# A change to a kernel

A Trainium2 kernel in raw Bass. Each change is traced through the code before it is run; then its result is given, and at the end why.

## The inputs

From the reference program:

~~~python
D_MODEL = 1024
BATCH = 1
SEQ = 256
DEPTH = 2
HEAD_DIM = 64
BLOCK = 128
A_HEADS = 8
A_KV_HEADS = 2
WINDOW = 128
B_HEADS = 8
FOX_BIAS_INIT = 3.0
C_HEADS = 8
IDX_HEADS = 4
IDX_DIM = 64
DSA_TOPK_MAX = 256
D_HEADS = 8
MLA_Q_RANK = 256
MLA_KV_RANK = 128
MLA_NOPE = 64
MLA_ROPE = 32
MLA_V = 64
ROPE_THETA = 10000.0
N_EXPERTS = 16
N_GROUPS = 4
EXPERTS_PER_GROUP = N_EXPERTS // N_GROUPS
TOPK_GROUPS = 1
TOPK_EXPERTS = 2
D_FF_EXPERT = 512
LN_EPS = 1e-5
RMS_EPS = 1e-6
ALPHA = (2 * DEPTH) ** 0.25
BETA = (8 * DEPTH) ** -0.25
N_EVEN = (DEPTH + 1) // 2
N_ODD = DEPTH // 2
MIX_WIDTH = A_HEADS * HEAD_DIM + B_HEADS * HEAD_DIM
EVEN_SIZES = (A_HEADS * HEAD_DIM, A_KV_HEADS * HEAD_DIM, A_KV_HEADS * HEAD_DIM,
              B_HEADS * HEAD_DIM, B_HEADS * HEAD_DIM, B_HEADS * HEAD_DIM, B_HEADS)
EVEN_VALUE_SLOTS = (2, 5)
ODD_VALUE_SLOTS = (2,)
N_SUB = 3
HALF_STEP = 0.5
D_FF = 2816
CONV_WIDTH = 4
EPS = 1e-6
LRU_WIDTH = D_MODEL
LRU_HEADS = 8
LRU_C = 8.0
def setup_inputs(seed=0):
    out = dict(first_inputs(seed))
    for name, value in second_inputs(seed + 1).items():
        if name != "x":
            out[name + "_2"] = value
    return out
def setup_inputs(seed=0):
    import zlib
    import numpy as np
    out = dict(_drawn_inputs(seed))
    spreads = {}
    factors = {'even_b_f': 40.008,
     'even_sinks': 2.713,
     'odd_q_norm': 8.0,
     'odd_kv_norm': 8.0,
     'lru_ba_2': 8.0,
     'lru_bx_2': 8.0,
     'ssd_conv_b_2': 3.327,
     'ssd_d_2': 3.231,
     'mlstm_conv_b_2': 2.97,
     'mlstm_norm_g_2': 2.886,
     'mlstm_skip_2': 4.309}
    for name, (base, spread) in spreads.items():
        noise = np.random.default_rng([zlib.crc32(name.encode()), seed]).standard_normal(out[name].shape)
        drawn = base * np.exp(spread * noise) if base else spread * noise
        out[name] = jnp.asarray(drawn.astype(out[name].dtype))
    for name, factor in factors.items():
        out[name] = (out[name] * factor).astype(out[name].dtype)
    return out
~~~

## The kernel

This version passes the check below. Parts that the changes do not touch are left out, as marked.

~~~python
from contextlib import ExitStack
import numpy as np
import concourse.bass as bass
from concourse import mybir
ALU = mybir.AluOpType
ACT = mybir.ActivationFunctionType
F32 = mybir.dt.float32
F32R = mybir.dt.float32r
AX = mybir.AxisListType
P = 128
T = 256
TT = T // P
D = 1024
KD = D // P
HD = 64
MW = P + T
# ... lines 17 to 54 left out
EVEN_IN, ODD_IN, HYB_IN = 2312, 1380, 4624
PW = 768
PC = 256
EVEN_SPANS = [(0, 256), (256, 1024), (1024, 1792), (1792, 2304)]
HYB_SPANS = [(1024, 1792), (1792, 2560), (4096, 4624), (2560, 3328), (3328, 4096), (0, 768), (768, 1024)]
C_ID, C_NEGW, C_NEGC, C_CAUS, C_TRIT, C_BD, C_COS, C_SIN, C_TIE, C_QSC, NCONST = np.cumsum(
# ... lines 61 to 69 left out
        self.pieces, self.used, self.n_proj, self.before = [], [], 0, None
# ... lines 71 to 73 left out
        self.kind, self.h, self.scale, self.at, self.q, self.k, self.v = kind, h, scale, at, q, k, v
# ... lines 75 to 145 left out
        r.n_proj = len(r.pieces)
# ... lines 147 to 209 left out
    for r, after in zip(work, work[1:]):
        after.before = r
    for r, after in zip(plan, plan[1:]):
        r.scaled_by_pool = r.kind in ("even", "moe", "odd") and after.kind in ("even", "moe", "odd")
    return items, plan, v2
def program(nc, a, out):
    items, plan, v2_end = make_plan(a)
    with ExitStack() as ctx:
        sems = {}
        def S(name):
            if name not in sems:
                sems[name] = ctx.enter_context(nc.semaphore(name))
            return sems[name]
        def sb(name, shape, dt=F32):
# ... lines 224 to 226 left out
        XN = sb("XN", [P, TT, D])
        XT = sb("XT", [P, KD, T])
        ROWB = sb("ROWB", [P, 2, D])
        CON = sb("CON", [P, NCONST])
        COL = sb("COL", [P, ROW_TILES * P])
        MOD = sb("MOD", [P, 2, 72])
# ... lines 233 to 244 left out
        ST = sb("ST", [P, 192])
        NAR = 16192
        WGH, WGL = (sb(n, [P, 2, 2 * KD * P], F32R) for n in ("WGH", "WGL"))
# ... lines 248 to 250 left out
        with nc.sbuf_tensor("AR", [P, NAR], F32) as AR:
# ... lines 252 to 260 left out
        PS = ctx.enter_context(nc.psum_tensor("PS", [P, 8, 512], F32))
        PSY = PS[:, 0:4, :].rearrange("p (t h) n -> p t (h n)", t=TT)
        ID = CON[:, C_ID:C_ID + P]
# ... lines 264 to 278 left out
            def c(self, ins):
                self.n += 1
                ins.then_inc(S(self.name), 1)
                self.e.wait_ge(S(self.name), self.n)
# ... lines 283 to 287 left out
        LG = carve(A0 + 1024, 2, MW)
        PB = carve(A0 + 1024 + 2 * MW, 2, MW)
# ... lines 290 to 300 left out
        TMO = carve(0, TT, ODD_IN)
# ... lines 302 to 305 left out
        SELM = carve(A1 + 5120, MW)
        SCR = carve(A1 + 5120 + MW, MW)
        TMPS = carve(A1 + 5120 + 2 * MW, MW)
        CQT = carve(A1 + 6272, 3, T)
        WUKV = carve(A1 + 6272 + 768, 1024)
# ... lines 311 to 344 left out
        GA = carve(0, 8, T)
        XL = carve(2048, 8, T)
        ZH = carve(4096, 8, T)
        XBC = carve(6144, 12, T)
        RAW = carve(9216, 2, T + 3)
# ... lines 350 to 360 left out
        ACD = carve(11784 + 4096, 64)
# ... lines 362 to 488 left out
        def _(sp):
# ... lines 490 to 505 left out
            def experts(r):
# ... lines 507 to 510 left out
                for p, (i, what, h) in enumerate(MOE_PIECES):
# ... lines 512 to 525 left out
                    raw, _, _ = expert_piece(r, p)
# ... lines 527 to 552 left out
            for t in range(TT):
                sp.wait_ge(S("final"), t + 1)
                sp.dma_start(out[0][t * P:(t + 1) * P, :], XN[:, t, :]).then_inc(S("stored"), 16)
# ... lines 556 to 558 left out
        def _(pool):
            def ld(dst, src, name):
                pool.dma_start(dst, src, allow_slow_non_contiguous=True).then_inc(S(name), 16)
# ... lines 562 to 617 left out
            for n, r in enumerate(plan):
# ... lines 619 to 668 left out
                if r.name == "mlstm":
# ... lines 670 to 672 left out
                    for h in range(4):
# ... lines 674 to 677 left out
                        for dst, w in zip(BDS[h], (0, 2)):
                            for j in range(4):
                                ins = nc.gpsimd.tensor_tensor(
                                    dst[:, j, :].rearrange("p (n o) -> p n o", o=4),
                                    bc(WQKV[:, w, 4 * h + j, :].unsqueeze(1), (P, 32, 4)),
                                    CON[:, C_BD:C_BD + 128].rearrange("p (n o) -> p n o", o=4), ALU.mult)
# ... lines 684 to 691 left out
        def _(pe):
            mm = nc.tensor.matmul
            def columns():
                pe.wait_ge(S("con_load"), 16)
                pe.wait_ge(S("rows_load"), 16 * N_ROWS[0])
                for t in range(ROW_TILES):
                    m = min(P, NROWS - t * P)
                    nc.tensor.transpose(PS[:, 4 + t, 0:m], ROWS_IN[0:m, t * P:(t + 1) * P], ID[0:m, 0:m])\
                      .then_inc(S("cols_ps"), 1)
            def trn(u, src):
                if u == 0:
                    pe.wait_ge(S("con_load"), 16)
                for t in range(TT):
                    pe.wait_ge(S(f"xn{t}"), u + 1)
                    for j in range(4):
                        for i in range(2):
                            ins = nc.tensor.transpose(PS[:, 4 + j, i * T + t * P:i * T + (t + 1) * P],
# ... lines 709 to 714 stand in the diff
            def out_piece(r, p, k0, split):
                pe.wait_ge(S("piece_lo"), r.pb + p + 1)
                pe.wait_ge(S("x_low"), split + k0 // 2 + 1)
                _, hi, lo = piece(r, p)
                last = p == len(r.pieces) - 1
                by_k = [(k, t) for k in range(2) for t in range(TT)]
                for k, t in sorted(by_k, key=lambda x: x[1]) if last else by_k:
                    if last and k == 0 and t == 1:
                        ins.then_inc(S("y0"), 1)
                    for q, (x_, w_) in enumerate(((XTH, hi), (XTH, lo), (XTL, hi))):
# ... lines 725 to 729 left out
            def project(r, evac):
                for p in range(r.n_proj):
                    w, i, c0 = r.pieces[p][3], p // 3, PC * (p % 3)
# ... lines 733 to 738 left out
                    if c0 == 0 and i >= 2:
                        pe.wait_ge(S(evac), i - 1)
                    pe.wait_ge(S("piece_lo"), r.pb + p + 1)
                    _, hi, lo = piece(r, p)
                    for t in range(TT):
                        for k in range(KD):
                            if p == 0 and t == 0 and k % 2 == 0:
                                pe.wait_ge(S("x_low"), r.sb + k // 2 + 1)
                            for q, (x_, w_) in enumerate(((XTH, hi), (XTH, lo), (XTL, hi))):
                                ins = mm(PS[:, 4 * (i % 2) + 2 * t + c0 // 512, c0 % 512:c0 % 512 + w],
# ... lines 749 to 751 left out
            def project_tile(r, f, banks):
# ... lines 753 to 758 left out
                _, hi, lo = piece(r, p)
                for k in range(KD):
                    if f == 0 and k % 2 == 0:
                        pe.wait_ge(S("x_low"), r.sb + k // 2 + 1)
                    for q, (w_, x_) in enumerate(((hi, XTH), (hi, XTL), (lo, XTH))):
# ... lines 764 to 766 left out
            def attention(r, units):
                groups = GROUPS[r.name]
                first = {i: g for g, (_, i) in enumerate(groups)}
                def transposed(g):
# ... lines 771 to 774 left out
                    for t in range(TT):
# ... lines 776 to 788 left out
                        else:
                            h = i - 8
                            ins = nc.tensor.transpose(q_, TMO[:, t, HD * h:HD * h + P], ID)
                            if i == 8:
                                ins = nc.tensor.transpose(k_[0:HD, :], TMO[:, t, 512:576], ID)
                    ins.then_inc(S("qk_ps"), 1)
                def scores(i):
# ... lines 796 to 801 left out
                    for t, (c0, c1) in enumerate(BLK):
                        ins = mm(PS[:, 2 + b, c0:c1], w.q[:, t * P:(t + 1) * P], w.k[:, 0:c1 - c0],
                                 start=True, stop=True)
                    ins.then_inc(S("scores"), 1)
                def probs(i):
# ... lines 807 to 810 left out
                    for c in range(3):
                        ins = nc.tensor.transpose(PS[:, 4 + b, c * P:(c + 1) * P], PB[:, b, c * P:(c + 1) * P], ID)
# ... lines 813 to 838 left out
            def even(r):
                trn(r.u, X)
                pe.wait_ge(S("xt"), 8 * (r.u + 1))
                project(r, "tm_even")
                pe.wait_ge(S("cols"), ROW_TILES)
                pe.wait_ge(S("tm_even"), 3)
                attention(r, units_of("even"))
                trn(r.u + 1, XN)
                pe.wait_ge(S("xt"), 8 * (r.u + 2))
                out_rows(r)
            def odd(r):
# ... lines 850 to 887 stand in the diff
                out_rows(r)
            def hidden_layer(r, beside):
                turn = MOD_TURNS.get(r.name)
                def gate_up(j):
                    pe.wait_ge(S("lo_gu"), r.cb + j + 1)
                    if j >= 2:
                        pe.wait_ge(S("hidden"), r.cb + j - 1)
                    b = j % 2
                    for m in range(2):
                        for k in range(KD):
                            if j == 0 and m == 0 and k % 2 == 0:
                                pe.wait_ge(S("x_low"), r.sb + k // 2 + 1)
                            w = slice((m * KD + k) * P, (m * KD + k + 1) * P)
                            for q, (w_, x_) in enumerate(((WGH, XTH), (WGH, XTL), (WGL, XTH))):
# ... lines 902 to 943 left out
            def mod_sums(turn, dst):
# ... lines 945 to 1220 left out
            def hyb(r):
# ... lines 1222 to 1260 left out
                def spread(h):
# ... lines 1262 to 1270 left out
                    mm(PS[:, b, T:MW], one, AC[:, P:T], start=False, stop=True).then_inc(S("spread"), 1)
# ... lines 1272 to 1303 left out
            def mlstm(r):
# ... lines 1305 to 1333 left out
                def scores(h):
# ... lines 1335 to 1356 left out
                    mm(PS[:, 4, T:MW], one, MR[0:4, 1, P:T], start=False, stop=True).then_inc(S("mspread"), 1)
# ... lines 1358 to 1363 left out
                def values(h):
                    pe.wait_ge(S("pm"), h + 1)
                    pe.wait_ge(S("v2"), 2 * (h + 1))
                    for t in range(TT):
                        for s in range(t + 1):
                            c0 = s * T if t == s else P
                            ins = mm(PS[:, 4, MW + t:MW + t + 1], PM[:, c0:c0 + P], ONES[:, 0:1],
                                     start=s == 0, stop=s == t)
                    for t in range(TT):
                        for s in range(t + 1):
                            c0 = s * T if t == s else P
# ... lines 1375 to 1404 left out
        EPSC, SD, RSTD, SSQ = ST[:, 28:30], ST[:, 30:32], ST[:, 32:34], ST[:, 34:36]
        NM = ST[:, 36:40].rearrange("p (b t) -> p b t", b=2)
        SM = ST[:, 40:44].rearrange("p (b t) -> p b t", b=2)
        ES = ST[:, 44:48].rearrange("p (b t) -> p b t", b=2)
        RC = ST[:, 48:52].rearrange("p (b t) -> p b t", b=2)
        SSQ4 = ST[:, 52:56]
        CACT = ST[:, 56:64]
        NSINK = ST[:, 64:72]
        WI = ST[:, 72:80].rearrange("p (t h) -> p t h", t=TT)
        SD4, RS4 = ST[:, 84:88], ST[:, 88:92]
# ... lines 1415 to 1425 left out
        def _(act):
# ... lines 1427 to 1430 left out
            def root_of_variance(eps):
                count["var"] += 1
                act.wait_ge(S("var"), count["var"])
                f(SD, MV[:, :, 1], ACT.Sqrt, bias=eps).then_inc(S("sd"), 1)
            def norm_roots(r):
                for t in range(TT):
                    count["var"] += 1
                    act.wait_ge(S("var"), count["var"])
                    f(SD[:, t:t + 1], MV[:, t, 1:2], ACT.Sqrt, bias=EPSC[:, 0:1]).then_inc(S("sd"), 1)
                    if t == 0 and r.scaled_by_pool:
                        act.wait_ge(S("norm_in"), r.ln + 1)
                        f(X[:, 0, :], X[:, 0, :], ACT.Identity, scale=RSTD[:, 0:1], bias=NMR0).then_inc(S("xn0"), 1)
            def root_of_squares():
                f(ST[0:1, 94:95], EPSC[0:1, 1:2], ACT.Sqrt)
                for t in range(TT):
# ... lines 1446 to 1450 left out
                    f(SD[:, t:t + 1], SSQ[:, t:t + 1], ACT.Sqrt, bias=EPSC[:, 1:2]).then_inc(S("sd"), 1)
            def softplus_exp(e, a_):
                count["sp"] += 1
                act.wait_ge(S("sp_a"), count["sp"])
                f(e, a_, ACT.Exp, scale=-1.0).then_inc(S("sp_e"), 1)
            def trn_out(r, u, mod=False, norm=False):
                for k in range(KD):
                    act.wait_ge(S("xt_ps"), 4 * u + k // 2 + 1)
                    src = PS[:, 4 + k // 2, (k % 2) * T:(k % 2 + 1) * T]
                    if mod:
                        i = r.layer * 3 + r.sub
                        f(XT[:, k, :], src, ACT.Identity, scale=MODA[:, i, k:k + 1],
                          bias=MOD[:, r.layer, r.sub * 24 + k:r.sub * 24 + k + 1]).then_inc(S("xt"), 1)
# ... lines 1464 to 1467 left out
                    else:
                        f(XT[:, k, :], src, ACT.Copy).then_inc(S("xt"), 1)
            def squares(r):
                root_of_squares()
            def high(r, p):
                if p >= len(r.pieces):
                    return
                n = r.pieces[p][0]
                act.wait_ge(S(f"w_land{n % SLOTS}"), LANDS[n])
                if r.quarter and p < r.n_proj + 2:
                    if r.frees[p] is not None:
                        act.wait_ge(S("w_used"), r.used[r.frees[p]])
                    elif r.quarter[p] is not None:
                        act.wait_ge(S("gate_up"), r.cb - 1 + r.quarter[p] // 2)
                elif p >= 2:
                    act.wait_ge(S("w_used"), r.used[p - 2])
                elif r.before and r.before.kind == "moe":
                    act.wait_ge(S("m_used"), N_PIECE * (r.before.me + 1) - 2)
                elif r.cb:
                    act.wait_ge(S("gate_up"), r.cb - 1 + (p + len(r.pieces)) % 2)
                raw, hi, _ = piece(r, p)
                f(hi, raw, ACT.Copy).then_inc(S("piece_hi"), 1)
# ... lines 1490 to 1498 left out
            def gate_row_out(r):
                act.wait_ge(S("row_ps"), r.v2 + 1)
                f(ROWB[:, 0, :], PS[:, 6:8, :].rearrange("p j n -> p (j n)"), ACT.Copy).then_inc(S("row"), 1)
            def attention(r, units):
                n = len(units)
                first = {i: g for g, (_, i) in enumerate(GROUPS[r.name])}
                def copies(g):
# ... lines 1506 to 1509 left out
                    if kind == "window":
                        if i >= 4:
                            act.wait_ge(S("scores"), r.ub + i - 2)
                        f(w.q, q_, ACT.Copy, scale=CON[:, C_QSC + i // 2:C_QSC + i // 2 + 1]).then_inc(S("qk"), 1)
                        if i % 4 == 0:
                            for m in range(2):
                                f(KZ[HD * m:HD * m + HD, i // 2 + m, :], k_[0:HD, :], ACT.Copy).then_inc(S("qk"), 1)
                    elif kind == "fox":
                        if i >= 12:
                            act.wait_ge(S("scores"), r.ub + i - 2)
                        for m in range(2):
                            rows = slice(HD * m, HD * m + HD)
                            f(units[i + m].q[0:HD, :], q_[rows, :], ACT.Copy, scale=w.scale).then_inc(S("qk"), 1)
                            f(units[i + m].k[0:HD, :], k_[rows, :], ACT.Copy).then_inc(S("qk"), 1)
                    elif kind == "mla":
                        if i >= 2:
                            act.wait_ge(S("scores"), r.ub + i - 1)
                        f(w.q[0:96, :], q_[0:96, :], ACT.Copy, scale=w.scale).then_inc(S("qk"), 1)
                        f(w.k[0:96, :], k_[0:96, :], ACT.Copy).then_inc(S("qk"), 1)
                    else:
                        act.wait_ge(S("scores"), r.ub + (7 if i == 8 else 8 if i == 10 else i - 2))
                        f(w.q, q_, ACT.Copy, scale=CON[:, C_QSC + (i - 8) // 2:C_QSC + (i - 8) // 2 + 1])\
                            .then_inc(S("qk"), 1)
                        if i == 8:
                            for m in range(2):
                                f(KZO[HD * m:HD * m + HD, m, :], k_[0:HD, :], ACT.Copy).then_inc(S("qk"), 1)
                for i in range(n + 2):
                    if i in first:
                        copies(first[i])
                    if i >= 2:
# ... lines 1540 to 1543 left out
                        f(PT[:, b, :], PS[:, 4 + b, 0:MW], ACT.Copy).then_inc(S("pt"), 1)
                    if 1 <= i <= n:
# ... lines 1546 to 1548 left out
                        if w.kind == "window":
                            act.wait_ge(S("logits"), 2 * (u + 1))
                            c(f(ES[:, b, :], NM[:, b, :], ACT.Exp, bias=SINK[:, w.h:w.h + 1]))
                        for t, (c0, c1) in enumerate(BLK):
                            act.wait_ge(S("logits"), 2 * u + t + 1)
                            f(PB[:, b, c0:c1], LG[:, b, c0:c1], ACT.Exp, scale=-1.0, bias=NM[:, b, t:t + 1],
                              accum_out=SM[:, b, t:t + 1]).then_inc(S("p"), 1)
            def even(r):
                trn_out(r, r.u)
                prepare(r)
                act.dma_start(CON[:, P:NCONST], a["const"][:, P:NCONST]).then_inc(S("con_load"), 16)
                for i in range(3):
                    for p in range(3 * i, 3 * i + 3 if i < 2 else 8):
                        high(r, p + 2)
                    act.wait_ge(S("w_used"), r.used[3 * i + 2])
                    f(TM[:, :, PW * i:PW * (i + 1)],
                      PS[:, 4 * (i % 2):4 * (i % 2) + 4, :].rearrange("p (t h) n -> p t (h n)", t=TT)[:, :, 0:PW],
                      ACT.Copy).then_inc(S("tm_even"), 1)
# ... lines 1567 to 1570 left out
                high(r, r.n_proj + 1)
                trn_out(r, r.u + 1)
                for p in range(r.n_proj, len(r.pieces)):
                    high(r, p + 2)
                expert_high(AFTER[r.name], 0)
                f(ST[0:1, 94:95], EPSC[0:1, 1:2], ACT.Sqrt)
                norm_roots(r)
            def odd(r):
                trn_out(r, r.u, norm=True)
                for i, w in enumerate((PW, ODD_IN - PW)):
                    for p in range(3 * i, 3 * i + 3 - i):
                        high(r, p + 2)
                    act.wait_ge(S("w_used"), r.used[3 * i + 2])
# ... lines 1584 to 1611 stand in the diff
                    high(r, p + 2)
                expert_high(AFTER[r.name], 0)
                f(ST[0:1, 94:95], EPSC[0:1, 1:2], ACT.Sqrt)
                norm_roots(r)
            def mod_load(r, m):
                if m >= TURN * (3 if r.kind == "moe" else 4):
                    return
                q = TURN * MOD_TURNS[r.name] + m
                turn, k = q // TURN, q % TURN
                if q >= 2:
                    act.wait_ge(S("mod_acc"), q - 1)
                src = a["ada_w_2"][turn // 9, k * P:(k + 1) * P, AW * (turn % 9):AW * (turn % 9 + 1)]
                act.dma_start(ADW[:, q % 2, :], src).then_inc(S(f"mod_land{q % 2}"), 16)
            def expert_high(r, p):
# ... lines 1626 to 1633 left out
                elif r.before:
                    act.wait_ge(S("w_used"), r.before.used[p - 2])
                raw, hi, _ = expert_piece(r, p)
                f(hi, raw, ACT.Copy).then_inc(S("m_hi"), 1)
            def split_high(r, j, gate_up):
                s, b = (r.n + j // CH) % SLOTS, j % 2
                gu, dn = raw_slot(r, j)
                if gate_up:
# ... lines 1642 to 1644 left out
                    elif r.before and r.before.kind == "moe":
                        act.wait_ge(S("m_used"), N_PIECE * (r.before.me + 1) - 2)
                    elif r.before and r.before.items:
                        act.wait_ge(S("gate_up"), r.cb + j - 1)
                    elif r.before:
                        act.wait_ge(S("w_used"), r.before.used[j - 2])
                    f(WGH[:, b, :].rearrange("p (k f) -> p k f", f=P), gu, ACT.Copy).then_inc(S("hi_gu"), 1)
                else:
# ... lines 1653 to 1655 left out
                    f(WDH[:, b, :], dn, ACT.Copy).then_inc(S("hi_dn"), 1)
# ... lines 1657 to 1686 left out
            def moe(r):
# ... lines 1688 to 1701 left out
                def hidden_high(i, t=0):
                    u = unit(i, t)
                    act.wait_ge(S("m_tr"), units + u + 1)
                    f(HTH[:, u % 2, :], PS[:, 4 + t, :], ACT.Copy).then_inc(S("m_unit"), 1)
                def picked_high(i):
                    x0 = (i % 2) * P
                    act.wait_ge(S("m_xg"), picks + pair(i)[-1] - DENSE + 1)
                    if i >= PACK:
                        src, hi, _ = packed_pair(i)
                        f(hi, src, ACT.Copy).then_inc(S("m_xgh"), 2)
# ... lines 1712 to 1723 left out
                def sums_high_last():
# ... lines 1725 to 1728 left out
                    f(YH[:, 0:512], PS[:, 6, :], ACT.Copy, scale=gate).then_inc(S("m_yh"), 1)
                    act.wait_ge(S("m_used"), base + N_PIECE)
                    f(YH[:, 512:1024], PS[:, 7, :], ACT.Copy, scale=gate).then_inc(S("m_yh"), 1)
                def taken(i, m):
                    act.wait_ge(S("m_used"), base + PIECE_AT[i, "gate" if m else "up", 1] + 1)
                    f(UE[:, m, :], PS[:, 5 - m, :], ACT.Copy).then_inc(S("m_unit"), 1)
# ... lines 1735 to 1737 left out
                def packed_high(i):
                    act.wait_ge(S("m_h"), units + unit(i) + 1)
                    f(HTH[:, i % 2, :].rearrange("p (c s) -> p c s", s=P)[:, :, 0:64],
                      HT.rearrange("p (c s) -> p c s", s=64), ACT.Copy).then_inc(S("m_unit"), 1)
# ... lines 1742 to 1753 left out
                f(TRI[:, :], TRI_IN, ACT.Copy).then_inc(S("m_prep"), 1)
# ... lines 1755 to 1828 left out
            def tap(r, f_, raw, banks, dst, w, b, n, i):
# ... lines 1830 to 1832 left out
                f(raw, PS[:, f_ % banks, 0:T], ACT.Copy).then_inc(S("tile_out"), 1)
            def tile_out(r, f_, dst, banks):
                act.wait_ge(S("w_used"), r.wb + f_ + 1)
                f(dst, PS[:, f_ % banks, 0:T], ACT.Copy).then_inc(S("tile_out"), 1)
            def hyb(r):
# ... lines 1838 to 1842 left out
                for f_, k in enumerate(HYB_TILES):
# ... lines 1844 to 1847 left out
                    if k < 8:
                        dst = GA[:, k, :]
                    elif 16 <= k < 24:
                        dst = ZH[:, k - 16, :]
                    elif k < 36:
                        dst = RAW[:, k % 2, 3:]
# ... lines 1854 to 1860 left out
                    elif k == 36:
                        act.wait_ge(S("w_used"), r.wb + f_ + 1)
                        act.wait_ge(S("small_load"), 16 * N_SMALL)
                        f(SPH[4], PS[0:16, f_ % 6, 0:T], ACT.Identity, bias=BF[0:16, 1:2]).then_inc(S("tile_out"), 1)
# ... lines 1865 to 1876 left out
                    if f_ == LRU_AT + 12:
                        act.wait_ge(S("lru_one"), 1)
                        f(RG, RG, ACT.Sqrt).then_inc(S("lru_root"), 1)
# ... lines 1880 to 1890 left out
                for h in range(16):
# ... lines 1892 to 1894 left out
                    for t, (c0, c1) in enumerate(((0, T), (T, MW))):
                        f(EH[:, h % 2, c0:c1], PS[:, 4 + h % 2, c0:c1], ACT.Exp,
                          bias=ACD[:, 16 * t + h:16 * t + h + 1]).then_inc(S("eh"), 1)
# ... lines 1898 to 1904 left out
                f(H2_RS[:, 0, :], H2_RS[:, 0, :], ACT.Sqrt).then_inc(S("sd"), 1)
                high(r, r.n_proj + 5)
                act.wait_ge(S("sq_out"), 2)
                f(H2_RS[:, 1, :], H2_RS[:, 1, :], ACT.Sqrt).then_inc(S("sd"), 1)
# ... lines 1909 to 1911 left out
            def lru_gates(i):
                act.wait_ge(S("lru_ps"), i + 1)
                b = 6 + i % 2
                f(RG[:, i, :], PS[:, b, 0:T], ACT.Sigmoid, bias=col("lru_ba_2", i)).then_inc(S("lru_gates"), 1)
                f(IG[:, i, :], PS[:, b, T:2 * T], ACT.Sigmoid, bias=col("lru_bx_2", i)).then_inc(S("lru_gates"), 1)
            def lru_decay(i):
                act.wait_ge(S("hyb_made"), 2)
                act.wait_ge(S("lru_gates"), 2 * i + 8)
                for m in range(i, i + 4):
                    f(H1[:, m, :], RG[:, m, :], ACT.Exp, scale=NSPL[:, m:m + 1])
                    f(RG[:, m, :], RG[:, m, :], ACT.Tanh, scale=SPL[:, m:m + 1]).then_inc(S("lru_at"), 1)
                act.wait_ge(S("lru_at"), i + 4)
                f(H2[:, i:i + 4, :], H1[:, i:i + 4, :], ACT.Square).then_inc(S("a_squared"), 1)
            def mlstm(r):
# ... lines 1926 to 1928 left out
                for f_ in range(32):
# ... lines 1930 to 1941 left out
                    if f_ == 24:
                        act.wait_ge(S("gadd"), 32)
                        f(SPX[4], PS[32:36, 6, 0:T], ACT.Copy).then_inc(S("f_row"), 1)
                    if f_ == 25:
                        softplus_exp(SPX[1], SPX[0])
                for h in range(4):
                    if h >= 2:
                        act.wait_ge(S("kq_ps"), h - 1)
                    for j in range(4):
                        act.wait_ge(S("qk2_ps"), 4 * h + j + 1)
                        f(NQ[:, 4 * (h % 2) + j, :], PS[:, j % 2, 0:T], ACT.Copy).then_inc(S("qk2"), 1)
# ... lines 1953 to 1956 left out
                    for t in range(TT):
                        act.wait_ge(S("v2_ps"), 2 * h + t + 1)
                        f(VM[:, t, :], PS[:, 2 + t, :], ACT.Copy).then_inc(S("v2"), 1)
                    if h == 0:
                        act.wait_ge(S("gtok"), 1)
                        f(ENM, GTOK[:, 1, :, :], ACT.Exp, scale=-1.0).then_inc(S("enm"), 1)
                    act.wait_ge(S("mspread"), h + 1)
                    for t, (c0, c1) in enumerate(((0, T), (T, MW))):
                        f(EM[:, c0:c1], PS[:, 4, c0:c1], ACT.Exp, bias=GTOK[:, 0, t, h:h + 1]).then_inc(S("em_exp"), 1)
# ... lines 1966 to 1973 left out
            act.dma_start(CON[:, 0:P], a["const"][:, 0:P]).then_inc(S("con_load"), 16)
# ... lines 1975 to 1979 left out
        def _(dve):
# ... lines 1981 to 1984 left out
            def mark():
                marks[0] += 1
                return V.memset(MARKS[0:1, marks[0]:marks[0] + 1], 0.0)
            def ts(out_, in_, s1, s2=None, o1=ALU.mult, o2=None):
                return V.tensor_scalar(out_, in_, s1, s2, o1, o2) if o2 is not None else \
                    V.tensor_scalar(out_, in_, s1, s2, o1)
            def tt(out_, x_, y_, op=ALU.mult):
                return V.tensor_tensor(out_, x_, y_, op)
            def stt(out_, x_, s, y_, o1, o2):
                return V.scalar_tensor_tensor(out=out_, in0=x_, scalar=s, in1=y_, op0=o1, op1=o2)
            def inverse(rstd, sd, name, what):
                dve.wait_ge(S("sd"), ROOT_AT[name, what])
                c(V.reciprocal(rstd, sd))
            def softplus(out_, x_, a_, e, d, w, beside=None):
# ... lines 1999 to 2001 left out
                mark().then_inc(S("sp_a"), 1)
# ... lines 2003 to 2017 left out
            def low(r, p):
                if p >= len(r.pieces):
                    return
                dve.wait_ge(S("piece_hi"), r.pb + p + 1)
                raw, hi, lo = piece(r, p)
                tt(lo, raw, hi.bitcast(F32), ALU.subtract).then_inc(S("piece_lo"), 1)
# ... lines 2024 to 2040 left out
            def residual_norm(r):
                if r.ln:
                    dve.wait_ge(S("x_ready"), r.ln)
                def finish(t):
# ... lines 2045 to 2048 left out
                    elif t == 0:
                        stt(NMR0, MV[:, 0, 0:1], -1.0, RSTD[:, 0:1], ALU.mult, ALU.mult).then_inc(S("norm_in"), 1)
# ... lines 2051 to 2053 left out
                for t in range(TT):
# ... lines 2055 to 2066 left out
                    mark().then_inc(S("var"), 1)
# ... lines 2068 to 2078 left out
                mark().then_inc(S("x_ready"), 1)
            def begin(r):
                for t in range(TT):
                    inverse(RSTD[:, t:t + 1], SD[:, t:t + 1], r.name, f"begin{t}")
                    ts(XN[:, t, :], X[:, t, :], RSTD[:, t:t + 1]).then_inc(S(f"xn{t}"), 1)
                if not early(r):
                    first_low(r, 0)
            def diagonals(r):
                i = r.layer * 3 + r.sub
                c(tt(DG, bc(ID.unsqueeze(1), (P, KD, P)), bc(MODG[:, i, :].unsqueeze(2), (P, KD, P))))
                mark().then_inc(S("diag"), 1)
            def residual_gate(r):
                dve.wait_ge(S("row"), r.v2 + 1)
                for t in range(TT):
# ... lines 2093 to 2097 left out
                    tt(X[:, t, :], X[:, t, :], XN[:, t, :], ALU.add).then_inc(S("xres"), 1)
# ... lines 2099 to 2101 left out
            def attention(r, units, beside=None):
                n = len(units)
                for i in range(n + 2):
# ... lines 2105 to 2110 left out
                    if i < n:
# ... lines 2112 to 2117 left out
                        if w.kind == "window":
                            bias, scale, bound = CON[:, C_NEGW:C_NEGW + MW], -slope, NSINK[:, w.h:w.h + 1]
                        elif w.kind == "dsa":
                            bias, scale, bound = SELM, -slope, 3.0e38
                        else:
                            bias, scale, bound = CON[:, C_CAUS:C_CAUS + MW], -1.0, 3.0e38
# ... lines 2124 to 2134 left out
            def columns():
# ... lines 2136 to 2140 left out
                mark().then_inc(S("cols_done"), 1)
            def even(r):
                dve.wait_ge(S("x_load"), 32)
                for t in range(TT):
                    mark().then_inc(S(f"xn{t}"), 1)
# ... lines 2146 to 2148 left out
                low(r, 2)
                V.memset(QF[HD:P, :, :], 0.0)
                low(r, 3)
# ... lines 2152 to 2154 left out
                low(r, 4)
                V.tensor_copy(QF[HD:HD + 8, :, :], bc(ID[HD:HD + 8, HD:HD + 8].unsqueeze(2), (8, 8, T)))
                dve.wait_ge(S("small_load"), 16 * N_SMALL)
                c(ts(NSINK, SINK[:, :], -1.0))
                for p in range(5, 8):
                    low(r, p)
                dve.wait_ge(S("w_used"), r.forget_used)
                ts(SPW[0:8, 0, :], PS[0:8, 3, 0:T], -1.0, BF[0:8, 0:1], ALU.mult, ALU.subtract).then_inc(S("forget"), 1)
                dve.wait_ge(S("forget"), 1)
                def last_low(k):
                    if k == 1:
                        low(r, 8)
                softplus(SPW[0:8, 5, :], *[SPW[0:8, k, :] for k in range(5)], beside=last_low)
                c(V.tensor_tensor_scan(NCT[0:8, :], ONES[0:8, :], SPW[0:8, 5, :], 0.0, ALU.mult, ALU.add))
                ts(CT[0:8, :], NCT[0:8, :], -1.0).then_inc(S("ct"), 1)
                V.tensor_copy(KF[HD:HD + 8, :, :], bc(NCT[0:8, :].unsqueeze(1), (8, 4, T))).then_inc(S("fox_rows"), 1)
                columns()
                low(r, 9)
# ... lines 2173 to 2175 left out
                for t in range(TT):
                    mark().then_inc(S(f"xn{t}"), 1)
                low(r, r.n_proj + 1)
                split_x(r, True)
                for p in range(r.n_proj, len(r.pieces)):
                    low(r, p + 2)
                residual_norm(r)
            def rope(dst1, dst2, x1, x2, cos, sin, s4):
                for s_, (x_, y_) in zip(s4, ((x1, cos), (x2, sin), (x1, sin), (x2, cos))):
                    c(tt(s_, x_, y_))
                c(tt(dst1, s4[0], s4[1], ALU.subtract))
                c(tt(dst2, s4[2], s4[3], ALU.add))
            def odd(r):
                first_low(r, 0)
                split_x(r)
                first_low(r, 1)
# ... lines 2192 to 2197 stand in the diff
                    c(ts(CQN[:, t, 2, :], TMO[:, t, 1220:1348], RS4[:, 2 + t:3 + t]))
# ... lines 2199 to 2214 stand in the diff
                for t in range(TT):
                    c(V.tensor_copy(DK[:, t, :, 64:96], bc(KR[:, t, :].unsqueeze(1), (P, 8, 32))))
                dve.wait_ge(S("dqkv"), 1)
                rope(DQ[:, :, :, 64:80], DQ[:, :, :, 80:96], DQ[:, :, :, 64:80], DQ[:, :, :, 80:96],
                     bc(cos.unsqueeze(2), (P, TT, 8, 16)), bc(sin.unsqueeze(2), (P, TT, 8, 16)),
                     [B_[:, i, 0:256].rearrange("p (t h d) -> p t h d", t=TT, h=8) for B_ in (LG, PB) for i in range(2)])
                dve.wait_ge(S("dqkv"), 2)
                c(V.tensor_copy(DK[:, 0, :, 0:64], DKV[:, 0, :, 0:64]))
                c(V.tensor_copy(DK[:, 1, :, 0:64], DKV[:, 1, :, 0:64]))
                mark().then_inc(S("odd_made"), 1)
                c(V.memset(KZO, 0.0))
                def select(i):
                    if i < 8:
                        for b, (c0, c1) in enumerate(BLK):
# ... lines 2229 to 2234 stand in the diff
                        c(tt(SELM, SELM, CON[:, C_NEGC:C_NEGC + MW], ALU.add))
                attention(r, units_of("odd"), select)
                for t in range(TT):
                    mark().then_inc(S(f"xn{t}"), 1)
                split_x(r, True)
                for p in range(r.n_proj, len(r.pieces)):
                    low(r, p + 2)
                residual_norm(r)
            def first_of(dst, x_, m, tie, n, tmp):
                c(V.tensor_reduce(m, x_, AX.X, ALU.max))
                c(tt(tmp, x_, bc(m.unsqueeze(2), (P, TT, n)), ALU.is_equal))
                c(tt(tmp, tmp, bc(tie.unsqueeze(1), (P, TT, n))))
                c(V.tensor_reduce(m, tmp, AX.X, ALU.max))
                c(tt(dst, tmp, bc(m.unsqueeze(2), (P, TT, n)), ALU.is_equal))
            def route(r):
# ... lines 2250 to 2257 left out
                for k, (i, j) in enumerate(((0, 1), (0, 2), (0, 3), (1, 2), (1, 3), (2, 3))):
                    c(tt(RP[:, :, :, k], q[:, :, :, i], q[:, :, :, j], ALU.add))
                c(V.tensor_reduce(grp, RP, AX.X, ALU.max))
                first_of(gone, grp, m, CON[:, C_TIE:C_TIE + 4], 4, gtmp)
                c(ts(gone, gone, 1.0, -NEG, ALU.subtract, ALU.mult))
# ... lines 2263 to 2265 left out
                first_of(one1, sel, m, CON[:, C_TIE:C_TIE + NE], NE, tmp)
                c(stt(sel, one1, 10 * NEG, sel, ALU.mult, ALU.add))
                first_of(one2, sel, m, CON[:, C_TIE:C_TIE + NE], NE, tmp)
                c(tt(one1, one1, one2, ALU.add))
                mark().then_inc(S("m_route"), 1)
# ... lines 2271 to 2274 left out
            def rank(r):
                dve.wait_ge(S("con_load"), 32 + 32 * (r.me + 1))
                dve.wait_ge(S("m_route_ps"), 3 * r.me + 2)
                c(stt(KEY, PS[:, 1, 1:NE], 16.0, EID, ALU.mult, ALU.subtract))
                mark().then_inc(S("m_route"), 1)
# ... lines 2280 to 2285 left out
            def reorder(r):
                c(V.memset(MRF, 0.0))
                for t in range(TT):
                    for k, dst in ((2, MRF), (11, GTR)):
                        v = RT[:, k, NE * t + 1:NE * t + NE]
                        c(tt(CMP, OH, bc(v.unsqueeze(1), (P, 15, 15))))
                        c(V.tensor_reduce(dst[:, t, 0:15], CMP, AX.X, ALU.add))
                V.tensor_copy(MKR[:, :, :], MRF).then_inc(S("m_route"), 1)
            def split_low(r, j, gate_up):
                b = j % 2
                gu, dn = raw_slot(r, j)
                if gate_up:
                    dve.wait_ge(S("hi_gu"), r.cb + j + 1)
                    high = WGH[:, b, :].bitcast(F32).rearrange("p (k f) -> p k f", f=P)
                    tt(WGL[:, b, :].rearrange("p (k f) -> p k f", f=P), gu, high, ALU.subtract).then_inc(S("lo_gu"), 1)
# ... lines 2301 to 2303 left out
            def mod_product(q):
                m = q % TURN
                dve.wait_ge(S(f"mod_land{q % 2}"), 16 * (q // 2 + 1))
                if m == 0:
                    if q:
                        dve.wait_ge(S("mod_ps"), q // TURN)
                    ts(ADC, ADW[:, q % 2, :], CACT[:, 0:1]).then_inc(S("mod_acc"), 1)
                else:
                    dve.wait_ge(S("mod_acc"), q)
                    stt(ADC, ADW[:, q % 2, :], CACT[:, m:m + 1], ADC, ALU.mult, ALU.add).then_inc(S("mod_acc"), 1)
# ... lines 2314 to 2528 left out
            def conv4(dst, x_, w, b, n, i, sem):
                for k in (2, 1):
                    c(stt(dst, x_[:, k:k + T], col(w, k * n + i), dst, ALU.mult, ALU.add))
                stt(dst, x_[:, 0:T], col(w, i), dst, ALU.mult, ALU.add).then_inc(S(sem), 1)
            def hyb(r):
                begin(r)
                c(V.memset(RAW[:, :, 0:3], 0.0))
                mark().then_inc(S("hyb_made"), 1)
# ... lines 2537 to 2540 left out
                for f_, k in enumerate(HYB_TILES):
# ... lines 2542 to 2549 left out
                    if f_ == 8:
# ... lines 2551 to 2554 left out
                        mark().then_inc(S("hyb_made"), 1)
# ... lines 2556 to 2559 left out
                    if f_ == DT_AT:
# ... lines 2561 to 2572 left out
                        mark().then_inc(S("dt_made"), 1)
                    if f_ == LRU_AT + 10:
                        dve.wait_ge(S("a_squared"), 2)
                        c(stt(RG, H2, 1.0, RG, ALU.add, ALU.mult))
                        mark().then_inc(S("lru_one"), 1)
                        mark().then_inc(S("hyb_made"), 1)
# ... lines 2579 to 2602 left out
                for g in range(2):
                    dve.wait_ge(S("cb_ps"), g + 1)
                    tt(CBM[:, g, :], PS[:, 2 + g, 0:MW], CON[:, C_TRIT:C_TRIT + MW]).then_inc(S("cbm"), 1)
# ... lines 2606 to 2616 left out
                def mean_square(g):
                    dve.wait_ge(S("sq_ps"), g + 1)
                    ts(H2_RS[:, g, :], PS[:, 4, 0:T], 1.0 / 512, EPS, ALU.mult, ALU.add).then_inc(S("sq_out"), 1)
# ... lines 2620 to 2653 left out
            def mlstm(r):
# ... lines 2655 to 2686 left out
                mark().then_inc(S("gtok_in"), 1)
# ... lines 2688 to 2692 left out
                def probs(h):
                    dve.wait_ge(S("em_exp"), 2 * (h + 1))
                    dve.wait_ge(S("kq_ps"), h + 1)
                    stt(PM, PS[:, 5, 0:MW], 512 ** -0.5, EM, ALU.mult, ALU.mult).then_inc(S("pm"), 1)
# ... lines 2697 to 2701 left out
                for h in range(4):
# ... lines 2703 to 2720 left out
                    mark().then_inc(S("hn"), 1)
# ... lines 2722 to 2734 left out
                    mark().then_inc(S("ym_read"), 1)
# ... lines 2736 to 2760 left out
            else:
                for t in range(TT):
                    c(V.tensor_copy(XN[:, t, :], X[:, t, :]))
                    mark().then_inc(S("final"), 1)
# ... lines 2765 to 2776 left out
~~~

## The check

Each version is built for the chip and then run in the instruction-level simulator with its race detector on. The run must end, and the outputs must be finite and agree with the reference within bounds. A version can fail by a data race, a semaphore race, a deadlock, NaN or inf, wrong values, a read of memory that it has not written, or a refusal by the build. The simulator fills memory that was never written with NaN and refuses most reads of bytes that still belong to an earlier tile.

## Change 1, to the kernel above

~~~diff
--- before.py
+++ after.py
@@ -709,6 +709,9 @@
                                                       src[:, t, (2 * j + i) * P:(2 * j + i + 1) * P], ID)
                         if t == TT - 1:
                             ins.then_inc(S("xt_ps"), 1)
+            def keep_warm(bank, n):
+                for _ in range(n):
+                    nc.tensor.transpose(PS[:, bank, 0:P], ID, ID)
             def out_rows(r, half=0):
                 for q in range(4):
                     out_piece(r, r.n_proj + 4 * half + q, 2 * q, r.sb + KD // 2 * (1 + half))
@@ -850,38 +853,47 @@
                 trn(r.u, X)
                 pe.wait_ge(S("xt"), 8 * (r.u + 1))
                 project(r, "tm_odd")
+                pe.wait_ge(S("tm_odd"), 1)
+                keep_warm(3, 8)
                 pe.wait_ge(S("tm_odd"), 2)
                 for h in range(5):
                     for t in range(TT):
                         ins = nc.tensor.transpose(PS[0:HD, h // 2, (h % 2) * T + t * P:(h % 2) * T + (t + 1) * P],
                                                   TMO[:, t, 640 + HD * h:640 + HD * (h + 1)], ID)
                 ins.then_inc(S("odd_ps"), 1)
-                pe.wait_ge(S("qit"), 3)
-                for h in range(4):
+                def dots(h):
                     for t, (c0, c1) in enumerate(BLK):
                         ins = mm(PS[:, 4 + h, c0:c1], QIT[0:HD, h, t * P:(t + 1) * P], QIT[0:HD, 4, 0:c1 - c0],
                                  start=True, stop=True)
                     ins.then_inc(S("dots"), 1)
+                keep_warm(3, 8)
+                pe.wait_ge(S("qit"), 3)
+                dots(0)
+                dots(1)
                 pe.wait_ge(S("odd_made"), 1)
                 for c in range(3):
                     for t in range(TT):
                         ins = nc.tensor.transpose(PS[:, c, t * P:(t + 1) * P], CQN[:, t, c, :], ID)
                 ins.then_inc(S("odd_ps"), 1)
+                dots(2)
+                dots(3)
                 pe.wait_ge(S("cqt"), 3)
                 pe.wait_ge(S("late_load"), 32)
-                pe.wait_ge(S("odd_made"), 2)
                 for t in range(TT):
                     for c0, c1 in ((0, 512), (512, 768)):
                         for k in range(2):
-                            ins = mm(PS[:, 4 + 2 * t + c0 // 512, 0:c1 - c0], CQT[:, k, t * P:(t + 1) * P],
+                            ins = mm(PS[:, 2 * t + c0 // 512, 0:c1 - c0], CQT[:, k, t * P:(t + 1) * P],
                                      WUQ[:, k, c0:c1], start=k == 0, stop=k == 1)
                 ins.then_inc(S("odd_ps"), 1)
+                pe.wait_ge(S("odd_relu"), 4)
                 for t in range(TT):
                     for h in range(2):
-                        ins = mm(PS[:, 2 * t + h, :], CQT[:, 2, t * P:(t + 1) * P], WUKV[:, 512 * h:512 * h + 512],
+                        ins = mm(PS[:, 4 + 2 * t + h, :], CQT[:, 2, t * P:(t + 1) * P], WUKV[:, 512 * h:512 * h + 512],
                                  start=True, stop=True)
                 ins.then_inc(S("odd_ps"), 1)
-                pe.wait_ge(S("odd_made"), 3)
+                pe.wait_ge(S("dqkv"), 1)
+                keep_warm(3, 14)
+                pe.wait_ge(S("odd_made"), 2)
                 attention(r, units_of("odd"))
                 trn(r.u + 1, XN)
                 pe.wait_ge(S("xt"), 8 * (r.u + 2))
@@ -1584,28 +1596,32 @@
                     f(TMO[:, :, PW * i:PW * i + w],
                       PS[:, 4 * i:4 * i + 4, :].rearrange("p (t h) n -> p t (h n)", t=TT)[:, :, 0:w],
                       ACT.Copy).then_inc(S("tm_odd"), 1)
-                act.wait_ge(S("tm_odd"), 2)
-                for m, (c0, c1) in enumerate(((964, 1220), (1220, 1348))):
-                    for t in range(TT):
-                        c(f(XN[:, 0, 0:c1 - c0], TMO[:, t, c0:c1], ACT.Square, scale=(c1 - c0) ** -0.5,
-                            accum_out=SSQ4[:, 2 * m + t:2 * m + t + 1]))
                 act.wait_ge(S("odd_ps"), 1)
                 for b in range(3):
                     m = 2 if b < 2 else 1
                     f(QIT[0:HD, 2 * b:2 * b + m, :],
                       PS[0:HD, b, 0:m * T].rearrange("p (m t) -> p m t", m=m), ACT.Copy).then_inc(S("qit"), 1)
-                f(SD4, SSQ4, ACT.Sqrt, bias=EPSC[:, 1:2]).then_inc(S("sd"), 1)
-                high(r, r.n_proj + 1)
+                    if b == 1:
+                        act.wait_ge(S("odd_sq"), 4)
+                        f(SD4, SSQ4, ACT.Sqrt, bias=EPSC[:, 1:2]).then_inc(S("sd"), 1)
+                def relu(h):
+                    act.wait_ge(S("dots"), h + 1)
+                    f((LG, PB)[h // 2][:, h % 2, :], PS[:, 4 + h, 0:MW], ACT.Relu).then_inc(S("odd_relu"), 1)
+                relu(0)
+                relu(1)
                 act.wait_ge(S("odd_ps"), 2)
                 for k in range(3):
                     g = col("odd_q_norm", k) if k < 2 else col("odd_kv_norm")
                     f(CQT[:, k, :], PS[:, k, 0:T], ACT.Copy, scale=g).then_inc(S("cqt"), 1)
+                relu(2)
+                relu(3)
                 act.wait_ge(S("odd_ps"), 3)
                 f(DQ.rearrange("p t h d -> p t (h d)"),
-                  PS[:, 4:8, :].rearrange("p (t h) n -> p t (h n)", t=TT)[:, :, 0:768], ACT.Copy).then_inc(S("dqkv"), 1)
+                  PS[:, 0:4, :].rearrange("p (t h) n -> p t (h n)", t=TT)[:, :, 0:768], ACT.Copy).then_inc(S("dqkv"), 1)
                 act.wait_ge(S("odd_ps"), 4)
                 f(DKV.rearrange("p t h d -> p t (h d)"),
-                  PS[:, 0:4, :].rearrange("p (t h) n -> p t (h n)", t=TT), ACT.Copy).then_inc(S("dqkv"), 1)
+                  PS[:, 4:8, :].rearrange("p (t h) n -> p t (h n)", t=TT), ACT.Copy).then_inc(S("dqkv"), 1)
+                high(r, r.n_proj + 1)
                 attention(r, units_of("odd"))
                 trn_out(r, r.u + 1)
                 for p in range(r.n_proj, len(r.pieces)):
@@ -2192,6 +2208,12 @@
                 V.memset(QK[96:P, :, :], 0.0)
                 for p in range(r.n_proj - 1):
                     low(r, p + 2)
+                dve.wait_ge(S("tm_odd"), 2)
+                for m, (c0, c1) in enumerate(((964, 1220), (1220, 1348))):
+                    for t in range(TT):
+                        V.tensor_tensor_reduce(((SELM, SCR), (TMPS, TMPS[:, P:]))[m][t][:, 0:c1 - c0], TMO[:, t, c0:c1], TMO[:, t, c0:c1], 1.0 / (c1 - c0), 0.0,
+                                               ALU.mult, ALU.add, SSQ4[:, 2 * m + t:2 * m + t + 1])\
+                            .then_inc(S("odd_sq"), 1)
                 inverse(RS4, SD4, "odd", "q")
                 for t in range(TT):
                     c(ts(CQN[:, t, 0:2, :].rearrange("p k d -> p (k d)"), TMO[:, t, 964:1220], RS4[:, t:t + 1]))
@@ -2199,16 +2221,12 @@
                 mark().then_inc(S("odd_made"), 1)
                 c(ts(WI, TMO[:, :, 960:964], 1.0 / 16))
                 for h in range(4):
-                    dve.wait_ge(S("dots"), h + 1)
+                    dve.wait_ge(S("odd_relu"), h + 1)
+                    z = (LG, PB)[h // 2][:, h % 2, :]
                     for t, (c0, c1) in enumerate(BLK):
-                        dst = SCR if h == 0 else TMPS
-                        c(ts(dst[:, c0:c1], PS[:, 4 + h, c0:c1], 0.0, WI[:, t, h:h + 1], ALU.max, ALU.mult))
-                    if h:
-                        c(tt(SCR, SCR, TMPS, ALU.add))
-                c(tt(SCR, SCR, CON[:, C_CAUS:C_CAUS + MW], ALU.add))
-                mark().then_inc(S("odd_made"), 1)
+                        before = CON[:, C_CAUS + c0:C_CAUS + c1] if h == 0 else SCR[:, c0:c1]
+                        c(stt(SCR[:, c0:c1], z[:, c0:c1], WI[:, t, h:h + 1], before, ALU.mult, ALU.add))
                 cos, sin = (CON[:, c0:c0 + 32].rearrange("p (t d) -> p t d", t=TT) for c0 in (C_COS, C_SIN))
-                low(r, r.n_proj + 1)
                 KR = TMPS[:, 0:64].rearrange("p (t d) -> p t d", t=TT)
                 rope(KR[:, :, 0:16], KR[:, :, 16:32], TMO[:, :, 1348:1364], TMO[:, :, 1364:1380], cos, sin,
                      [SELM[:, 32 * i:32 * i + 32].rearrange("p (t d) -> p t d", t=TT) for i in range(4)])
@@ -2229,6 +2247,8 @@
                             m8 = M8[:, 0:8] if b == 0 else M8B
                             c(V.max(m8, SCR[:, c0:c1]))
                             c(V.match_replace(SCR[:, c0:c1], m8, SCR[:, c0:c1], -3.0e38))
+                    if i == 12:
+                        low(r, r.n_proj + 1)
                     if i == 7:
                         c(ts(SELM, SCR, -2.0e38, None, ALU.is_le))
                         c(ts(SELM, SELM, 1.0, -NEG, ALU.subtract, ALU.mult))
~~~

### Trace

1. Hunks in order.
- PE gains `keep_warm(bank, n)`: n transposes of ID into `PS[:, bank, 0:P]`, with no increment.
- PE `odd`: three `keep_warm(3, …)` calls; dots split 0,1 / 2,3 around the CQN transposes; WUQ products move to banks 0-3 and WUKV products to 4-7; waits on `odd_relu` 4 and `dqkv` 1 are added; `odd_made` 3 becomes 2.
- ACT `odd`: Square passes removed; the root moves to after QIT copy b==1 behind `odd_sq` 4; four `relu` copies go into LG/PB; `dqkv` sources are swapped; `high(r, n_proj+1)` moves after both.
- DVE `odd`: four `tensor_tensor_reduce` into SELM, SCR, TMPS, TMPS[128:] with SSQ4 accumulators; the head sum becomes `stt` from LG/PB; the middle `odd_made` mark goes.
- DVE `select`: `low(r, n_proj+1)` at i == 12.

2. First `keep_warm(3, 8)`. Is bank 3 still being read? `tm_odd` 1 is the completion of ACT's copy of `PS[:, 0:4]`; the second copy reads 4-7. Projection tiles of i=1 write only banks 4-7. ID was loaded before `trn`'s transposes could run. No one else is in bank 3.

3. Second `keep_warm(3, 8)`. The five head transposes use banks h//2 = 0,0,1,1,2, and ACT's QIT copies read banks 0, 1, 2. Bank 3 stays out of that set. `odd_ps` 1 is incremented before these fillers, so ACT is not held back.

4. Third `keep_warm(3, 14)`. WUQ products for t=1, c0=512 land in bank 2*1+1 = 3, read by the first `dqkv` copy. `pe.wait_ge(S("dqkv"), 1)` precedes the fillers, so that read is over. ACT's next copy reads 4-7. Attention's scores into bank 3 come later on PE, whose matmuls complete in program order by the Trainium skill's TensorE page, so this write-after-write is ordered.

5. Dots into banks 4-7. Banks 4-7 held projection output until `tm_odd` 2, which PE waits for. `qit` 3 covers all five QIT planes, including QIT[0:HD, 4]. Blocks cover columns 0:MW, matching the passing code's read of the same blocks; with P=128 and MW=384 the relu reads `0:MW`. Closed if BLK spans MW, which softmax over `BLK` into PB followed by transposes of c = 0..2 confirms.

6. CQN transposes into banks 0-2: `qit` 3 means ACT has read them. Next, WUQ products into banks 0-3: `cqt` 3 means banks 0-2 are read, and bank 3 holds only filler. The removed wait `odd_made` 2 used to protect banks 4-7 from DVE's reading of the dots; now DVE does not read PSUM there, and ACT's four relu reads are covered by `odd_relu` 4 before WUKV products enter banks 4-7.

7. `odd_made` count: mark 1 after CQN, mark 2 after the DK copies, which follow `dve.wait_ge(S("dqkv"), 2)`. PE's wait for 2 therefore also covers ACT's read of banks 4-7 before attention writes 4+b. Old value 3, one mark removed: agrees.

8. Cycle check. PE waits `qit` 3; ACT's b==2 copy sits behind `odd_sq` 4; DVE gives that after lows 2..6 and `tm_odd` 2. With ODD_IN = 1380, n_proj = 6; ACT ran highs 2..6 before the second `tm_odd`, so DVE is not stuck. DVE then waits `sd`, which ACT gives with no PE dependency beyond `odd_ps` 1. PE's `odd_made` 1 needs DVE's CQN only. ACT's relu(0), relu(1) need dots 0,1, issued before that wait. Then cqt, dots 2,3, relu 2,3, `odd_ps` 3, `dqkv` 1, `odd_ps` 4, `dqkv` 2: PE's `odd_relu` 4 precedes no unmet ACT wait. No cycle.

9. Delayed piece 7. `high(r, 7)` waits `used[5]`, long met. `low(r, 7)` at i=12: odd has units 8..15 of dsa, so n = 16 and i=12 occurs, still after low 6 and before low 8, keeping the `piece_lo` count in order. Could `late_load` sit behind a weight load that needs this low, while attention needs `late_load`? The issuing lines are left out; nothing printed shows such a chain.

10. `tensor_tensor_reduce`. Inputs TMO after `tm_odd` 2; widths 256, 256, 128, 128; outputs SELM, SCR, TMPS 0:128, TMPS 128:256, all disjoint within MW = 384. Scale 1/n gives the mean square that Square with n^-0.5 gave. Each increments `odd_sq`, and ACT's root waits for 4, so all SSQ4 columns have landed. Do later DVE writes to SCR, SELM, TMPS race with these scratch writes? `inverse` waits on `sd`, which follows `odd_sq` 4, so they are complete. All are SBUF fp32 operands, legal on VectorE. `sd` order is unchanged: one increment, with none moved across it.

11. Relu values. max(x,0)·WI now splits into ACT Relu and `stt` mult/add. Starting from CAUS adds 0 at allowed columns, so the sum keeps the order h0..h3; masked columns stay large negative. Selection should not move. DVE waits `odd_relu` h+1, in ACT's issue order 0..3; `c` closes each step before SCR is reread.

12. LG/PB reuse. Later `rope` on DQ scratches LG and PB; it follows the `c`-closed `stt` reads and `dqkv` 1, which ACT issues after its relu writes. Attention's LG writes follow on DVE; ACT's PB writes wait on `logits`. Whether LG/PB or SELM/SCR/TMPS alias CQN, QIT or late weights this early rests on carves mostly left out; printed, CQT starts at A1+6272, exactly where TMPS ends, so there is no overlap there.

13. Weighing. No printed line gives a fault. The riskiest new accesses are the relu writes into LG/PB, earlier than any previous use, and the fillers in bank 3. The latter close by `tm_odd` 1 and `dqkv` 1; the former's readers close by `odd_relu` and `c`, with unseen aliasing as the residue. A pass is forecast.

Verdict before the run: it passes the check (chance of passing: 76 in 100).

### Result

The version passed the check.

## Why change 1 passed

A near version failed with a data race:

~~~text
RaceCondition: Single-core race (core 0)
WRITE(AR) without proper synchronization with prior op WRITE(AR) which is DVE instruction #486, but this WRITE is only synchronized with DVE instructions through #484.
Prior Instruction I-20162 : DVE TENSOR_TENSOR_REDUCE wait:S[tm_odd]>=2 out=[dt.float32@AR_set+13056:[[16192, 128], [1, 256]], dt.float32@ST_set+52:[[192, 128], [1, 1]]] in=[dt.float32@AR_set+964:[[16192, 128], [1, 256]], dt.float32@AR_set+964:[[16192, 128], [1, 256]], 0, 0.00390625] isa_opcode=174 verify=True op_name=TENSOR_TENSOR_REDUCE rd1_en=True subdim=0 shape=CustomDveShape.TTSS imm2=0.0 row=2 perf_max=0 stateful=False 
[cut]
~~~

From that version to this one:

~~~diff
--- before.py
+++ after.py
@@ -2212,5 +2212,5 @@
                 for m, (c0, c1) in enumerate(((964, 1220), (1220, 1348))):
                     for t in range(TT):
-                        V.tensor_tensor_reduce(SELM[:, 0:c1 - c0], TMO[:, t, c0:c1], TMO[:, t, c0:c1], 1.0 / (c1 - c0), 0.0,
+                        V.tensor_tensor_reduce(((SELM, SCR), (TMPS, TMPS[:, P:]))[m][t][:, 0:c1 - c0], TMO[:, t, c0:c1], TMO[:, t, c0:c1], 1.0 / (c1 - c0), 0.0,
                                                ALU.mult, ALU.add, SSQ4[:, 2 * m + t:2 * m + t + 1])\
                             .then_inc(S("odd_sq"), 1)
~~~

The riskiest spot is the run of four `V.tensor_tensor_reduce` instructions. They carry only `.then_inc(S("odd_sq"), 1)`, with no `c(...)` and no wait between them, so each may still be writing when the next starts.

The near version sent all four elementwise results to `SELM[:, 0:c1 - c0]`. Its message names the first as the prior write: output AR+13056, 256 wide, accumulator at ST+52 (`SSQ4` column 0). The later writer is cut off; likely it is the t=1 reduce. The rule comes from the message: two writes on VectorE to the same bytes need synchronization, and program order does not count.

Here `((SELM, SCR), (TMPS, TMPS[:, P:]))[m][t]` gives each reduce its own bytes. With SELM at 13056 and MW = 384, the ranges start at 13056, 13440, 13824 and 13952, with widths 256, 256, 128 and 128. The last ends at 14080, below CQT at 14208. The `SSQ4` columns also differ.

Reuse is covered: ACT takes the root only after `act.wait_ge(S("odd_sq"), 4)`, and DVE's `inverse(RS4, SD4, "odd", "q")` waits for that root's `sd` before the later SCR, SELM and TMPS writes.

On a chip. No chip run of this version is shown, and a pass in the simulator leaves that open.

The trace in hindsight. The forecast was right. Step 10 decided it: four disjoint scratch outputs, all counted by `odd_sq` 4 and covered again through `sd`. Its widths, and step 12's meeting of TMPS and CQT at A1+6272, recount correctly. Step 10 lists disjointness without saying that the four reduces may overlap in time, which is the hazard the near version hit. Step 9's wait on `used[5]` assumes that `high` does not take its `r.quarter` branch, whose data are left out; the unit order and the `late_load` chain are unprinted too. Step 12 leaves aliasing at LG/PB to carves mostly left out. The pass settles these doubts for the simulator.

To carry over. When several un-waited VectorE instructions replace serialized ones, check that even their throwaway outputs occupy different bytes, and that one wait covers all of them before those bytes are reused.
